# A change to a kernel

A Trainium2 kernel in raw Bass for eight cores. Each change is traced through the code before it is run; then its result is given, and at the end why.

## The reference

~~~python
import jax, jax.numpy as jnp
from jax import lax
import numpy as np
D_MODEL = 1024
BATCH = 8
SEQ = 2048
DEPTH = 1
D_MIX = D_MODEL
RET_WIDTH = D_MIX // 2
POOL_WIDTH = D_MIX - RET_WIDTH
RET_HEADS = 4
RET_HEAD_DIM = RET_WIDTH // RET_HEADS
RET_CHUNK = 128
ROPE_BASE = 10000.0
POOL_WINDOWS = (2, 4, 8, 16)
POOL_GROUPS = len(POOL_WINDOWS)
POOL_GROUP_DIM = POOL_WIDTH // POOL_GROUPS
IN_COLS = 4 * RET_WIDTH + POOL_WIDTH
N_GROUPS = 4
EXPERTS_PER_GROUP = 8
N_EXPERTS = N_GROUPS * EXPERTS_PER_GROUP
TOP_K_INNER = 2
D_EXPERT = 256
ALPHA = (2.0 * DEPTH) ** 0.25
BETA = (8.0 * DEPTH) ** -0.25
LN_EPS = 1e-5
kernel_name = "hymba_retention_pool_hiermoe_deepnorm_adaln"
def _layer_norm(x, w=None, b=None):
    xf = x.astype(jnp.float32)
    mu = jnp.mean(xf, axis=-1, keepdims=True)
    var = jnp.mean(jnp.square(xf - mu), axis=-1, keepdims=True)
    y = (xf - mu) * lax.rsqrt(var + LN_EPS)
    if w is not None:
        y = y * w.astype(jnp.float32) + b.astype(jnp.float32)
    return y.astype(x.dtype)
def _rotary(t, cos, sin):
    t1, t2 = jnp.split(t, 2, axis=-1)
    return jnp.concatenate([t1 * cos - t2 * sin, t1 * sin + t2 * cos], axis=-1)
def _retention(q, k, v):
    B, S, H, Dh = q.shape
    nc = S // RET_CHUNK
    lg = jnp.log1p(-jnp.exp2(-5.0 - jnp.arange(H, dtype=jnp.float32)))
    qc = q.reshape(B, nc, RET_CHUNK, H, Dh)
    kc = k.reshape(B, nc, RET_CHUNK, H, Dh)
    vc = v.reshape(B, nc, RET_CHUNK, H, Dh)
    i = jnp.arange(RET_CHUNK, dtype=jnp.float32)
    rel = i[:, None] - i[None, :]
    dmat = jnp.where(rel[None] >= 0, jnp.exp(jnp.maximum(rel, 0.0)[None] * lg[:, None, None]), 0.0)
    scores = jnp.einsum('bnchd,bnmhd->bnhcm', qc, kc) * dmat[None, None]
    intra = jnp.einsum('bnhcm,bnmhd->bnchd', scores, vc)
    k_decay = jnp.exp((RET_CHUNK - 1.0 - i)[None, :] * lg[:, None])
    kv = jnp.einsum('bnmhd,hm,bnmhe->nbhde', kc, k_decay, vc)
    chunk_decay = jnp.exp(RET_CHUNK * lg)[None, :, None, None]
    def step(state, kv_n):
        return state * chunk_decay + kv_n, state
    _, prev = lax.scan(step, jnp.zeros((B, H, Dh, Dh), jnp.float32), kv)
    q_decay = jnp.exp((i + 1.0)[:, None] * lg[None, :])
    cross = jnp.einsum('bnchd,nbhde,ch->bnche', qc, prev, q_decay)
    return (intra + cross).reshape(B, S, H, Dh)
def _multi_scale_pool(p):
    B, S, _ = p.shape
    pf = p.astype(jnp.float32)
    cs = jnp.concatenate([jnp.zeros((B, 1, POOL_WIDTH), jnp.float32), jnp.cumsum(pf, axis=1)], axis=1)
    t = jnp.arange(S)
    outs = []
    for g, w in enumerate(POOL_WINDOWS):
        lo_c, hi_c = g * POOL_GROUP_DIM, (g + 1) * POOL_GROUP_DIM
        csg = cs[:, :, lo_c:hi_c]
        upper = csg[:, 1:]
        lower = jnp.pad(csg[:, :S - w + 1], ((0, 0), (w - 1, 0), (0, 0)))
        count = jnp.minimum(t + 1, w).astype(jnp.float32)[None, :, None]
        outs.append((upper - lower) / count - pf[:, :, lo_c:hi_c])
    return jnp.stack(outs, axis=2)
def _hier_moe(u, w_group, b_group, w_router, b_router, w1, w3, w2):
    T = u.shape[0]
    gp = jax.nn.softmax((u @ w_group + b_group).astype(jnp.float32), axis=-1)
    g_prob, g_idx = lax.top_k(gp, 1)
    el = (u @ w_router + b_router).astype(jnp.float32).reshape(T, N_GROUPS, EXPERTS_PER_GROUP)
    sel = jnp.take_along_axis(el, g_idx[:, :, None], axis=1)[:, 0]
    top_v, top_i = lax.top_k(sel, TOP_K_INNER)
    cw = g_prob * jax.nn.softmax(top_v, axis=-1)
    within = jnp.einsum('tk,tke->te', cw, jax.nn.one_hot(top_i, EXPERTS_PER_GROUP, dtype=jnp.float32))
    gates = (jax.nn.one_hot(g_idx[:, 0], N_GROUPS, dtype=jnp.float32)[:, :, None] * within[:, None, :]).astype(u.dtype)
    y = jnp.zeros_like(u)
    for grp in range(N_GROUPS):
        h = jax.nn.silu(jnp.einsum('td,edf->tef', u, w1[grp])) * jnp.einsum('td,edf->tef', u, w3[grp])
        h = h * gates[:, grp, :, None]
        y = y + jnp.einsum('tef,efd->td', h, w2[grp])
    return y
def setup_inputs(seed: int = 0) -> dict:
    key = jax.random.key(seed)
    ks = jax.random.split(key, 24)
    D = D_MODEL
    nrm = jax.random.normal
    col_gain = jnp.concatenate([
        jnp.ones((2 * RET_WIDTH,), jnp.float32),
        jnp.full((RET_WIDTH,), BETA, jnp.float32),
        jnp.ones((RET_WIDTH,), jnp.float32),
        jnp.full((POOL_WIDTH,), BETA, jnp.float32),
    ])
    return {
        "x": nrm(ks[0], (BATCH, SEQ, D), jnp.float32),
        "c": nrm(ks[1], (BATCH, D), jnp.float32),
        "positions": jnp.broadcast_to(jnp.arange(SEQ, dtype=jnp.int32), (BATCH, SEQ)),
        "w_ada": nrm(ks[2], (DEPTH, D, 6 * D), jnp.float32) * D ** -0.5,
        "b_ada": 0.02 * nrm(ks[3], (DEPTH, 6 * D), jnp.float32),
        "w_in": nrm(ks[4], (DEPTH, D, IN_COLS), jnp.float32) * D ** -0.5 * col_gain,
        "ret_gn_w": 1.0 + 0.02 * nrm(ks[5], (DEPTH, RET_WIDTH), jnp.float32),
        "w_pool": nrm(ks[6], (DEPTH, POOL_GROUPS, POOL_GROUP_DIM, POOL_GROUP_DIM), jnp.float32) * POOL_GROUP_DIM ** -0.5,
        "pool_scale": 1.0 + 0.02 * nrm(ks[7], (DEPTH, POOL_WIDTH), jnp.float32),
        "w_out": nrm(ks[8], (DEPTH, D_MIX, D), jnp.float32) * D_MIX ** -0.5 * BETA,
        "ln1_w": 1.0 + 0.02 * nrm(ks[9], (DEPTH, D), jnp.float32),
        "ln1_b": 0.02 * nrm(ks[10], (DEPTH, D), jnp.float32),
        "w_group": nrm(ks[11], (DEPTH, D, N_GROUPS), jnp.float32) * D ** -0.5,
        "b_group": 0.01 * nrm(ks[12], (DEPTH, N_GROUPS), jnp.float32),
        "w_router": nrm(ks[13], (DEPTH, D, N_EXPERTS), jnp.float32) * D ** -0.5,
        "b_router": 0.01 * nrm(ks[14], (DEPTH, N_EXPERTS), jnp.float32),
        "w1": nrm(ks[15], (DEPTH, N_GROUPS, EXPERTS_PER_GROUP, D, D_EXPERT), jnp.float32) * D ** -0.5 * BETA,
        "w3": nrm(ks[16], (DEPTH, N_GROUPS, EXPERTS_PER_GROUP, D, D_EXPERT), jnp.float32) * D ** -0.5 * BETA,
        "w2": nrm(ks[17], (DEPTH, N_GROUPS, EXPERTS_PER_GROUP, D_EXPERT, D), jnp.float32) * D_EXPERT ** -0.5 * BETA,
        "ln2_w": 1.0 + 0.02 * nrm(ks[18], (DEPTH, D), jnp.float32),
        "ln2_b": 0.02 * nrm(ks[19], (DEPTH, D), jnp.float32),
    }
def reference(x, c, positions, w_ada, b_ada, w_in, ret_gn_w, w_pool, pool_scale, w_out,
              ln1_w, ln1_b, w_group, b_group, w_router, b_router, w1, w3, w2, ln2_w, ln2_b):
    B, S, D = x.shape
    inv_freq = ROPE_BASE ** (-jnp.arange(0, RET_HEAD_DIM, 2, dtype=jnp.float32) / RET_HEAD_DIM)
    ang = positions.astype(jnp.float32)[..., None] * inv_freq
    cos, sin = jnp.cos(ang)[:, :, None, :], jnp.sin(ang)[:, :, None, :]
    c_act = jax.nn.silu(c)
    for l in range(DEPTH):
        ada = (c_act @ w_ada[l] + b_ada[l])[:, None, :]
        shift1, scale1, gate1, shift2, scale2, gate2 = jnp.split(ada, 6, axis=-1)
        u = _layer_norm(x) * (1.0 + scale1) + shift1
        proj = u @ w_in[l]
        q, k, v, g, p = jnp.split(proj, [RET_WIDTH, 2 * RET_WIDTH, 3 * RET_WIDTH, 4 * RET_WIDTH], axis=-1)
        hs = (B, S, RET_HEADS, RET_HEAD_DIM)
        qr = _rotary(q.reshape(hs).astype(jnp.float32), cos, sin)
        kr = _rotary(k.reshape(hs).astype(jnp.float32), cos, sin) * RET_HEAD_DIM ** -0.5
        r = _retention(qr, kr, v.reshape(hs).astype(jnp.float32))
        r_mu = jnp.mean(r, axis=-1, keepdims=True)
        r_var = jnp.mean(jnp.square(r - r_mu), axis=-1, keepdims=True)
        r = ((r - r_mu) * lax.rsqrt(r_var + LN_EPS)).reshape(B, S, RET_WIDTH) * ret_gn_w[l]
        ret_out = jax.nn.silu(g) * r.astype(x.dtype)
        pooled = _multi_scale_pool(p).astype(x.dtype)
        pool_out = jnp.einsum('bsgc,gcd->bsgd', pooled, w_pool[l]).reshape(B, S, POOL_WIDTH) * pool_scale[l]
        mix = jnp.concatenate([ret_out, pool_out], axis=-1) @ w_out[l]
        x = _layer_norm(ALPHA * x + gate1 * mix, ln1_w[l], ln1_b[l])
        u2 = _layer_norm(x) * (1.0 + scale2) + shift2
        y = _hier_moe(u2.reshape(B * S, D), w_group[l], b_group[l], w_router[l], b_router[l],
                      w1[l], w3[l], w2[l]).reshape(B, S, D)
        x = _layer_norm(ALPHA * x + gate2 * y, ln2_w[l], ln2_b[l])
    return x
~~~

## The kernel

This version passes the check below. Parts that the changes do not touch are left out, as marked.

~~~python
import numpy as np
from contextlib import ExitStack
import concourse.bass as bass
import concourse.mybir as mybir
from concourse.bass_utils import run_bass_kernel_spmd
F32 = mybir.dt.float32
BF16 = mybir.dt.bfloat16
I32 = mybir.dt.int32
ALU = mybir.AluOpType
AF = mybir.ActivationFunctionType
AX = mybir.AxisListType
T = 2048
D = 1024
NT = 16
H = 4
NE = 32
ALPHA = 2.0 ** 0.25
LN_EPS = 1e-5
POOL_WINDOWS = (2, 4, 8, 16)
BIG = 1.0e9
TWO_PI = float(2.0 * np.pi)
CAP = 256
NOV = 15
NU = NE + NOV
# ... lines 25 to 30 stand in the diff
GRAN = 16
DMA_SEMS = {"sp": 24, "pool": 24}
class Prog:
# ... lines 34 to 39 stand in the diff
        self.regs = {}
    def region(self, name, off, n):
        self.reg[name] = (off, n)
    def _keys(self, name):
        r = self.reg.get(name)
        if r is None:
            return (name,)
        return range(r[0] // GRAN, (r[0] + r[1] + GRAN - 1) // GRAN)
    def _add(self, eng, fns, reads, writes, cost, mb, rank):
        if eng in ("act", "dve"):
            pr = [r for r in reads if r.startswith("pb")]
            reads = [r for r in reads if not r.startswith("pb")]
            writes = list(writes) + pr
        i = len(self.ops)
        preds = set()
        for name in reads:
            for k in self._keys(name):
# ... lines 57 to 59 left out
                s[1].append(i)
        for name in writes:
            for k in self._keys(name):
                s = self.state.setdefault(k, [None, []])
                if s[0] is not None:
                    preds.add(s[0])
                preds.update(s[1])
                self.state[k] = [i, []]
        preds.discard(i)
        self.ops.append([eng, fns, preds, cost, mb, rank])
        return i
# ... lines 71 to 79 stand in the diff
            self.bulk.append(i)
        return i
    def schedule(self):
        n = len(self.ops)
        succ = [[] for _ in range(n)]
        left = [0] * n
        for i, o in enumerate(self.ops):
            left[i] = len(o[2])
            for p in o[2]:
                succ[p].append(i)
        lat = {"pe": 0.45, "act": 0.2, "dve": 0.15, "pool": 0.25, "sp": 0.2}
# ... lines 91 to 93 left out
        for i in range(n):
            if not left[i]:
                ready[self.ops[i][0]].append(i)
# ... lines 97 to 100 left out
        while len(order) < n:
            best = None
            for e in ENGS:
# ... lines 104 to 106 left out
                c = min((self.ops[i][5] + i, i) for i in ready[e] if est[i] <= t0 + 0.02)
# ... lines 108 to 111 left out
            order.append(i)
            eng, _, _, cost, mb, _ = self.ops[i]
            self.starts[i] = (t0, cost)
            t0 = max(t0, est[i])
            if mb is None:
                free[e] = t0 + cost
# ... lines 118 to 136 left out
    def emit(self, nc, stack):
# ... lines 138 to 145 left out
        for i in order:
            eng, fns, preds, _, mb, _ = self.ops[i]
            sn = seen[eng]
            waits = {}
            need = [info[p] for p in preds]
            key = None
            if mb is not None:
                key = ("d", eng, nd[eng] % DMA_SEMS[eng])
# ... lines 154 to 168 left out
            if mb is None:
                cnt[eng] += 1
                info[i] = (eng, cnt[eng], dict(sn), len(info))
                streams[eng].append((list(waits.items()), fns, eng))
            else:
                dval[key] = dval.get(key, 0) + 16
                info[i] = (key, dval[key], dict(sn), len(info))
                streams[eng].append((list(waits.items()), fns, key))
        sems = {}
        for e in ENGS:
            sems[e] = stack.enter_context(nc.semaphore("s_" + e))
        for key in dval:
            sems[key] = stack.enter_context(nc.semaphore("d_%s_%d" % (key[1], key[2])))
# ... lines 182 to 204 left out
def _consts():
# ... lines 206 to 215 left out
    invf = (np.concatenate([inv_freq, inv_freq]) / (2 * np.pi))[:, None]
# ... lines 217 to 220 left out
    amat = np.zeros((128, 3, 4, 128), np.float64)
# ... lines 222 to 231 left out
    rcst = np.zeros((128, 288), np.float64)
    rcst[:, 0:128] = np.arange(128)[None, :]
    for k in range(2):
        for n in range(NT):
            rcst[:, 128 + k * NT + n] = k * T + n * 128 + m + 1.0
    rcst[:, 160:192] = 4096 * np.arange(32)[None, :]
    rcst[:, 192:256] = (32 * (np.arange(64) // 2) + np.arange(64) % 2)[None, :]
    rcst[:, 256:271] = np.arange(15)[None, :]
    rcst[:, 271] = m
    rcst[:, 272:279] = (CAP * np.arange(1, 8))[None, :]
    rcst[:, 279:281] = np.arange(2)[None, :]
# ... lines 243 to 246 left out
    small[:, 8:9] = invf
    f = lambda a: np.ascontiguousarray(a.astype(np.float32))
    return dict(rcst=f(rcst), tri=f(tri), ident=f(np.eye(128)), perm=f(perm), mask=f(mask.reshape(128, 512)),
                small=f(small), amat=f(amat.reshape(128, 1536))), cd
# ... lines 251 to 254 left out
def build_nc():
    consts, CD = _consts()
    nc = bass.Bass("TRN2", target_bir_lowering=False)
    def din(name, shape, dt=F32):
        return nc.dram_tensor(name, list(shape), dt, kind="ExternalInput").ap()
    x = din("x", [T, D])
    cols = din("cols", [128, 64])
    pos = din("pos", [1, T], I32)
    w_ada = din("w_ada", [128, 12 * 4096])
    w_in = din("w_in", [128, 5 * 4096])
    w_pool = din("w_pool", [128, 512])
    w_out = din("w_out", [128, 8192])
    ln1w = din("ln1w", [1, D]); ln1b = din("ln1b", [1, D])
    ln2w = din("ln2w", [1, D]); ln2b = din("ln2b", [1, D])
    wr = din("wr", [128, 288]); br = din("br", [1, 36])
    w123 = din("w123", [NE * 128, 6144])
    c_rt = din("rcst", [128, 288]); c_tri = din("tri", [128, 128])
    c_ident = din("ident", [128, 128]); c_perm = din("perm", [128, 128])
# ... lines 273 to 278 stand in the diff
    X, CAT, WO, S0 = 0, 16384, 24576, 28672
    st = ExitStack()
    with st:
        M = st.enter_context(nc.sbuf_tensor("M", [128, 50632], F32))
        RC = st.enter_context(nc.sbuf_tensor("RC", [128, 1552], F32))
        G2 = st.enter_context(nc.sbuf_tensor("G2", [128, 1024], F32))
        pps = [st.enter_context(nc.psum_tensor("pp%d" % i, [128, 1024], F32)) for i in range(4)]
# ... lines 286 to 291 left out
        def B(names, off, ncol, dt=F32, pat=None, **kw):
            for nm in (names if isinstance(names, (list, tuple)) else [names]):
                P.region(nm, off, ncol)
            v = M[:, off:off + ncol]
            if dt != F32:
                v = v.bitcast(dt)
            if pat:
                v = v.rearrange(pat, **kw)
            return v
# ... lines 301 to 305 left out
        def dve(fn, reads, writes, cost, **kw):
            return P.op("dve", fn, reads, writes, cost, **kw)
        def act(fn, reads, writes, cost, **kw):
            return P.op("act", fn, reads, writes, cost, **kw)
        def pe(fns, reads, writes, cost, **kw):
            return P.op("pe", fns, reads, writes, cost, **kw)
        ident = C(128); identb = C(64, BF16); permb = C(64, BF16)
        colsb = C(64)
        ccol, bcol, psc, gnc = colsb[:, 0:8], colsb[:, 8:56], colsb[:, 56:60], colsb[:, 60:64]
        adaCol = C(48); cbf = C(4, BF16); sm = C(16)
        vdec, epsq, invf = sm[:, 0:4], sm[:, 4:8], sm[:, 8:9]
        wr_sb = C(288).rearrange("p (k n) -> p k n", k=8)
        br_b = C(36); stat = C(256); gst_all = C(160); adaT = C(128); rcst = C(288); negh = C(4)
        wsl = {}
        for j, blk in enumerate(WORDER):
            wsl[blk] = B("win%d" % blk, X + j * 2048, 2048, BF16, "p (k n) -> p k n", k=8)
        uTb = [B(["uT%d_%d" % (i, k) for k in range(0)], X + 10240 + i * 2048, 2048, BF16, "p (k t) -> p k t", k=8) for i in range(2)]
        for i in range(2):
            for k in range(8):
                P.region("uT%d_%d" % (i, k), X + 10240 + i * 2048 + k * 256, 256)
        xn = [B("xn%d" % i, X + 14336 + i * 512, 512, BF16) for i in range(4)]
        ada = [B("ada%d" % i, (CAT + i * 2048) if i < 4 else (WO + (i - 4) * 2048), 2048, BF16, "p (k n) -> p k n", k=8) for i in range(6)]
        cat = []
        for t in range(NT):
            cat.append(B([], CAT + t * 512, 512, BF16, "p (k t) -> p k t", k=8))
            P.region("catlo%d" % t, CAT + t * 512, 256)
            P.region("cathi%d" % t, CAT + t * 512 + 256, 256)
        catall = M[:, CAT:CAT + 8192].bitcast(BF16).rearrange("p (n k t) -> p n k t", n=16, k=8)
        wout = B("wout", WO, 4096, BF16, "p (k d) -> p k d", k=8)
        for k in range(8):
            P.region("wout%d" % k, WO + k * 512, 512)
        s_ = S0
        cs_all = B([], s_, 2048); sn_all = B([], s_ + 2048, 2048)
        for b in range(4):
# ... lines 340 to 345 stand in the diff
        pooled = B([], s_ + 8448, 1024, BF16, "p (n g t) -> p n g t", n=4, g=4)
        for i in range(4):
            P.region("pooled%d" % i, s_ + 8448 + i * 256, 256)
        rt1 = [B("rt1%d" % i, s_ + 9472 + i * 512, 512) for i in range(2)]
        rt2 = [B("rt2%d" % i, s_ + 10496 + i * 512, 512) for i in range(2)]
        qb = [B("qb%d" % i, s_ + 11520 + i * 256, 256, BF16) for i in range(2)]
        qT = [B([], s_ + 12032 + i * 2048, 1024, BF16, "p (h t) -> p h t", h=4) for i in range(2)]
        krT = [B([], s_ + 13056 + i * 2048, 1024, BF16, "p (h t) -> p h t", h=4) for i in range(2)]
        for i in range(2):
            for h in range(4):
                P.region("q%d_%d" % (i, h), s_ + 12032 + i * 2048 + h * 256, 256)
                P.region("k%d_%d" % (i, h), s_ + 13056 + i * 2048 + h * 256, 256)
        NV = 6
        vt = [B("v%d" % i, s_ + 16128 + i * 256, 256, BF16) for i in range(NV)]
        kt = [B("kt%d" % i, s_ + 17664 + i * 256, 256, BF16) for i in range(2)]
        S = B("S", s_ + 18176, 512)
        prev = [B("prev%d" % i, s_ + 18688 + i * 256, 256, BF16) for i in range(2)]
        maskT = B("maskT", s_ + 19200, 512, F32, "p (h c) -> p h c", h=4)
        sT = [B("sT%d" % i, s_ + 19712 + i * 256, 256, BF16, "p (h c) -> p h c", h=4) for i in range(2)]
        sg = [B("sg%d" % i, s_ + 20224 + i * 256, 256, BF16) for i in range(2)]
# ... lines 366 to 408 stand in the diff
        act(lambda e: e.activation(out=cs_all, in_=cs_all, func=AF.Sin, scale=TWO_PI), ["cs%d" % b for b in range(4)], ["cs%d" % b for b in range(4)], 1.9)
        def ada_chunk(j):
            sl = j if j < 4 else 4 + j % 2
            bank = 6 + j % 2
            c0 = j * 4
            fns = []
            for i in range(4):
                for k in range(8):
                    fns.append(lambda e, i=i, k=k: e.matmul(pb(bank)[:, i:i + 1], lhsT=ada[sl][:, k, i * 128:(i + 1) * 128], rhs=cbf[:, k:k + 1],
                                                           start=(k == 0), stop=(k == 7)))
            pe(fns, ["cbf", "ada%d" % sl], ["pb%d" % bank], 3.6)
# ... lines 420 to 422 left out
            if addv:
                dve(lambda e: e.tensor_scalar(out=adaCol[:, c0:c0 + 4], in0=adaCol[:, c0:c0 + 4], scalar1=32.0, scalar2=None, op0=ALU.mult),
                    ["adaCol%d" % j], ["adaCol%d" % j], 0.12)
        def gate_row(j0, dst, key, mul):
# ... lines 427 to 435 left out
            act(lambda e: e.activation(out=dst, in_=pp(3), func=AF.Copy, scale=mul), ["pb6", "pb7"], [key], c_act(1024))
        def ln_tail(col0, key, eps, two=False):
            s1, s2, nm, rs = [stat[:, col0 + i:col0 + i + 1] for i in range(4)]
            dve(lambda e: e.tensor_scalar(out=nm, in0=s1, scalar1=-1.0 / 1024.0, scalar2=None, op0=ALU.mult), [key + "s1"], [key + "nm"], 0.13)
            dve(lambda e: e.scalar_tensor_tensor(out=rs, in0=s1, scalar=nm, in1=s2, op0=ALU.mult, op1=ALU.add), [key + "s1", key + "nm", key + "s2"], [key + "rs"], 0.15)
            dve(lambda e: e.tensor_scalar(out=rs, in0=rs, scalar1=1024.0 * eps, scalar2=None, op0=ALU.add), [key + "rs"], [key + "rs"], 0.13)
            P.op("pool", lambda e: e.tensor_tensor(out=rs, in0=rs, in1=negh[:, 0:1], op=ALU.pow), [key + "rs", "negh"], [key + "rs"], 0.65)
# ... lines 443 to 451 stand in the diff
            act(lambda e: e.activation(out=xn[i], in_=xb, func=AF.Copy, accum_out=stat[:, c0:c0 + 1]), [kx], ["xn%d" % i, key + "s1"], 1.25)
            nm, rs = ln_tail(c0, key, LN_EPS)
            dve(lambda e: e.tensor_scalar(out=xn[i], in0=xb, scalar1=nm, scalar2=rs, op0=ALU.add, op1=ALU.mult), [kx, key + "nm", key + "rs"], ["xn%d" % i], 0.81)
        def a1_block(b):
            u = uTb[b % 2]
            for j in range(4):
                bank = j % 2
# ... lines 459 to 471 left out
        def tok_proj(t, blk):
# ... lines 473 to 476 left out
            pe([lambda e, kc=kc: e.matmul(pb(bank), lhsT=u[:, kc, is_], rhs=wsl[blk][:, kc, :], start=(kc == 0), stop=(kc == 7)) for kc in range(8)],
               ["uT%d_%d" % (b % 2, kc) for kc in range(8)] + ["win%d" % blk], ["pb%d" % bank], 1.8)
            return bank
        def p_tile(t):
# ... lines 481 to 485 left out
            for g in range(4):
                gs = slice(g * 128, (g + 1) * 128)
                rhs = amat0[:, g, :] if t == 0 else amat[:, 0, g, :]
                fns.append(lambda e, gs=gs, rhs=rhs: e.matmul(pb(4)[:, gs], lhsT=pc[:, gs], rhs=rhs, start=True, stop=(t == 0)))
# ... lines 490 to 505 left out
        def rot(b, which, h):
# ... lines 507 to 511 left out
            bs = slice(b * 512, (b + 1) * 512)
# ... lines 513 to 518 left out
            dst = (qT if which == 0 else krT)[b % 2]
# ... lines 520 to 525 left out
        def ret_a(t):
# ... lines 527 to 540 left out
            if t < NT - 1:
# ... lines 542 to 544 left out
                dve(lambda e: e.tensor_tensor(out=kt[t % 2].rearrange("p (h d) -> p h d", h=4), in0=pbb(b0)[:, 0:512].rearrange("p (h d) -> p h d", h=4),
                                              in1=vdec.unsqueeze(2).to_broadcast([128, 4, 128]), op=ALU.mult),
                    ["pb%d" % b0, "sm"], ["kt%d" % (t % 2)], 0.69)
# ... lines 548 to 550 left out
                for h in range(4):
                    dve(lambda e, h=h: e.scalar_tensor_tensor(out=S[:, hsl[h]], in0=S[:, hsl[h]], scalar=CD[h], in1=pb(b2)[:, hsl[h]], op0=ALU.mult, op1=ALU.add),
# ... lines 553 to 556 left out
            for h in range(4):
                fns.append(lambda e, h=h: e.matmul(pb(7)[:, hsl[h]], lhsT=sT[t % 2][:, h, :], rhs=v[:, hsl[h]], start=True, stop=False))
                fns.append(lambda e, h=h: e.matmul(pb(7)[:, hsl[h]], lhsT=qr[:, h, is_], rhs=prev[t % 2][:, hsl[h]], start=False, stop=True))
# ... lines 560 to 568 left out
            dve(lambda e: e.tensor_tensor(out=gr, in0=gm.rearrange("p (h two) -> p h two", two=2)[:, :, 1], in1=epsq, op=ALU.add), gms + ["sm"], [gk + "r"], 0.15)
            P.op("pool", lambda e: e.tensor_tensor(out=gr, in0=gr, in1=negh, op=ALU.pow), [gk + "r", "negh"], [gk + "r"], 1.0)
            for h in range(4):
                dve(lambda e, h=h: e.tensor_scalar(out=rn[:, hsl[h]], in0=pb(7)[:, hsl[h]], scalar1=gm[:, 2 * h:2 * h + 1], scalar2=gr[:, h:h + 1],
                                                   op0=ALU.subtract, op1=ALU.mult), ["pb7", gk + "r"] + gms, ["rn"], 0.29)
            dve(lambda e: e.tensor_tensor(out=ro[t % 2], in0=rn, in1=sg[t % 2], op=ALU.mult), ["rn", "sg%d" % (t % 2)], ["ro%d" % (t % 2)], 0.69)
        def ret_b(t):
            hsl = [slice(h * 128, (h + 1) * 128) for h in range(4)]
            b3 = r_bank()
            pe([lambda e, h=h: e.transpose(out=pbb(b3)[:, hsl[h]], in_=ro[t % 2][:, hsl[h]], identity=identb) for h in range(4)],
# ... lines 579 to 604 stand in the diff
                if b < 3:
                    a1_tile(t + 4)
                if t % 2 == 1 and t < 16:
                    j = 4 + t // 2
                    ada_chunk(j)
                    if j + 2 < 12:
                        ada_load(j + 2)
                if b > 0:
                    v_tile(t - 4)
                    ret_a(t - 4)
                    if t - 5 >= 0:
                        ret_b(t - 5)
            pool_block(b)
# ... lines 618 to 624 stand in the diff
        sc2_b = B("sc2b", S0 + 8192, 1024); sh2_b = B("sh2b", S0 + 9216, 1024)
        junk = B("junk", S0 + 10240, 512, BF16)
        lgt_all = B([], S0 + 10752, 576, F32, "p (n c) -> p n c", n=16)
        for t in range(NT):
            P.region("lgt%d" % t, S0 + 10752 + t * 36, 36)
        P.region("lgt", S0 + 10752, 576)
        def a5_head():
            P.dma("pool", lambda e: e.dma_start(out=wout.rearrange("p k d -> p (k d)"), in_=w_out), writes=["wout"], mb=4.2)
            gate_row(4, gate_b, "gate_b", 1.0)
            for k in range(8):
                if k < 4:
                    dve(lambda e, k=k: e.scalar_tensor_tensor(out=wout[:, k, :], in0=wout[:, k, :], scalar=gnc[:, k:k + 1], in1=gate_b, op0=ALU.mult, op1=ALU.mult),
# ... lines 637 to 657 stand in the diff
                pe([lambda e, kc=kc, hh=hh: e.matmul(pb(2 * mp + hh), lhsT=cat[t][:, kc, :], rhs=wout[:, kc, hh * 512:(hh + 1) * 512],
                                                     start=(kc == 0), stop=(kc == 7)) for kc in range(8)],
                   ["catlo%d" % t, "cathi%d" % t, "wout"], [mk[hh]], 1.8)
# ... lines 661 to 667 stand in the diff
            dve(lambda e: e.scalar_tensor_tensor(out=at, in0=at, scalar=rs, in1=ln1b_b, op0=ALU.mult, op1=ALU.add, accum_out=stat[:, c2:c2 + 1]),
                ["ln1b", k1 + "rs"], [ka, k2 + "s1"], 1.32)
            act(lambda e: e.activation(out=junk, in_=at, func=AF.Square, accum_out=stat[:, c2 + 1:c2 + 2]), [ka], ["junk", k2 + "s2"], 1.25)
            nm2, rs2 = ln_tail(c2, k2, LN_EPS)
            xq = xn2[i]
            kx = "xn2%d" % i
            dve(lambda e: e.scalar_tensor_tensor(out=xq, in0=at, scalar=nm2, in1=sc2_b, op0=ALU.add, op1=ALU.mult), [ka, "sc2b", k2 + "nm"], [kx], 1.24)
            dve(lambda e: e.scalar_tensor_tensor(out=xq, in0=xq, scalar=rs2, in1=sh2_b, op0=ALU.mult, op1=ALU.add), ["sh2b", k2 + "rs"], [kx], 1.24)
            P.dma("pool", lambda e: e.dma_start(out=u2d[t * 128:(t + 1) * 128, :], in_=xq), reads=[kx], writes=["u2d%d" % t], mb=0.5)
            for hf in range(2):
                pe([lambda e, kc=kc: e.transpose(out=pb(2 + kc // 4)[:, (kc % 4) * 128:(kc % 4 + 1) * 128], in_=xq[:, kc * 128:(kc + 1) * 128], identity=ident)
                    for kc in range(hf * 4, hf * 4 + 4)], [kx, "ident"], ["pb%d" % (2 + hf)], 0.8)
            act(lambda e: e.activation(out=u2f[i].rearrange("p k t -> p (k t)"), in_=pp(1), func=AF.Copy), ["pb2", "pb3"], ["u2f%d" % i], c_act(1024))
            pe([lambda e, kc=kc: e.matmul(pb(4)[:, 0:36], lhsT=u2f[i][:, kc, :], rhs=wr_sb[:, kc, :], start=(kc == 0), stop=(kc == 7)) for kc in range(8)],
               ["u2f%d" % i, "wr"], ["pb4"], 2.6)
            dve(lambda e: e.tensor_tensor(out=lgt_all[:, t, :], in0=pb(4)[:, 0:36], in1=br_b, op=ALU.add), ["pb4", "brb"], ["lgt%d" % t], 0.19)
        wbase = [S0 + 12080, S0 + 15152, CAT, CAT + 3072, CAT + 6144, CAT + 9216, S0 + 18224]
        wflat = [B("w%d" % i, o, 3072, BF16) for i, o in enumerate(wbase)]
# ... lines 686 to 688 left out
        ug = [B("ug%d" % i, S0 + i * 512, 512, BF16) for i in range(2 * NUG)]
        IX = S0 + 4096
        gidx = B([], IX, 96, I32); sidx = B([], IX + 96, 96, I32); gslot = B([], IX + 192, 96); widx = B("widx", IX + 288, 16, I32)
        for nm, off in (("gidx", 0), ("sidx", 96), ("gslot", 192)):
            P.region(nm + "sta", IX + off, 64)
            P.region(nm + "ovr", IX + off + 64, 32)
        uTg = [B([], S0 + 4400 + i * 1024, 1024, BF16, "p (k t) -> p k t", k=8) for i in range(2)]
        for i in range(2):
            for a in range(2):
                P.region("uTg%d%d" % (i, a), S0 + 4400 + i * 1024 + a * 512, 512)
        hT = [B("hT%d" % i, S0 + 6448 + i * 256, 256, BF16, "p (c t) -> p c t", c=2) for i in range(2)]
        s_t = [B("s_t%d" % i, S0 + 6960 + i * 512, 512) for i in range(2)]
        yst = [B("yst%d" % i, S0 + 7984 + i * 1024, 1024) for i in range(4)]
        seq = list(range(11))
        rest = list(range(11, NE))
        ov = list(range(NE, NU))
# ... lines 705 to 720 left out
        def sg_(off, ncol, dt=F32):
            v = M[:, Q + off:Q + off + ncol]
            return v.bitcast(dt) if dt != F32 else v
        def onehot(c0, n, table, ps, first, last, cc):
            i = cc % 2
            cs = slice(c0, c0 + 4)
# ... lines 727 to 798 left out
        def slots_out(n, ps, c0, key, off):
# ... lines 800 to 804 left out
            cs = slice(c0, c0 + n)
# ... lines 806 to 814 left out
        def route_over():
# ... lines 816 to 824 left out
            def dw(fn, rd=(), cost=0.6, wr=("rW",)):
                dve(fn, ["rW"] + list(rd), list(wr), cost)
# ... lines 827 to 830 left out
            dm(lambda e: e.tensor_tensor(out=cmp7, in0=totS.unsqueeze(2).to_broadcast([128, 32, 7]),
                                         in1=thr7.unsqueeze(1).to_broadcast([128, 32, 7]), op=ALU.is_gt), ["rcst"], 0.4)
            dm(lambda e: e.tensor_reduce(out=cpad[0][:, 16:48], in_=cmp7, axis=AX.X, op=ALU.add), (), 0.4)
            dm(lambda e: e.tensor_copy(out=ovn, in_=cpad[0][:, 16:48]))
            for i, s in enumerate((1, 2, 4, 8, 16)):
# ... lines 836 to 838 left out
            dm(lambda e: e.tensor_tensor(out=obase, in0=incl, in1=ovn, op=ALU.subtract))
            bo = lambda ap_: ap_.unsqueeze(1).to_broadcast([128, 15, 32])
            i15 = io15.unsqueeze(2).to_broadcast([128, 15, 32])
            dw(lambda e: e.tensor_tensor(out=ow1, in0=i15, in1=bo(obase), op=ALU.is_ge), ["rcst", "rg"])
            dw(lambda e: e.tensor_tensor(out=ow2, in0=i15, in1=bo(incl), op=ALU.is_lt), ["rcst", "rg"])
            dw(lambda e: e.tensor_tensor(out=ow1, in0=ow1, in1=ow2, op=ALU.mult))
            dw(lambda e: e.tensor_tensor(out=ow2, in0=ow1, in1=bo(obase), op=ALU.mult), ["rg"])
            dw(lambda e: e.tensor_reduce(out=wob[:, 0:15], in_=ow2, axis=AX.X, op=ALU.add))
            dw(lambda e: e.tensor_tensor(out=ow1, in0=ow1, in1=bo(ep1), op=ALU.mult), ["rcst"])
            dw(lambda e: e.tensor_reduce(out=weo[:, 0:15], in_=ow1, axis=AX.X, op=ALU.add))
            dw(lambda e: e.tensor_tensor(out=wob[:, 0:15], in0=io15, in1=wob[:, 0:15], op=ALU.subtract), ["rcst"], 0.16)
            dw(lambda e: e.tensor_scalar(out=wz[:, 0:15], in0=weo[:, 0:15], scalar1=16.0, scalar2=-15.0, op0=ALU.mult, op1=ALU.add), (), 0.16)
            dw(lambda e: e.tensor_tensor(out=wob[:, 0:15], in0=wob[:, 0:15], in1=wz[:, 0:15], op=ALU.add), (), 0.16)
            dw(lambda e: e.scalar_tensor_tensor(out=iotaO.rearrange("p (o x) -> p o x", x=2), in0=wob[:, 0:15].unsqueeze(2).to_broadcast([128, 15, 2]), scalar=2.0,
                                                in1=io2.unsqueeze(1).to_broadcast([128, 15, 2]), op0=ALU.mult, op1=ALU.add), ["rcst"], 0.2, ["iotaO"])
            dw(lambda e: e.tensor_scalar(out=wz[:, 0:15], in0=weo[:, 0:15], scalar1=0.5, scalar2=1.0e6, op0=ALU.is_lt, op1=ALU.mult), (), 0.2)
            dw(lambda e: e.tensor_scalar(out=weo[:, 0:15], in0=weo[:, 0:15], scalar1=-1.0, scalar2=128.0, op0=ALU.add, op1=ALU.mult), (), 0.2)
            dw(lambda e: e.scalar_tensor_tensor(out=weo[:, 0:15], in0=weo[:, 0:15], scalar=pcol, in1=wz[:, 0:15], op0=ALU.add, op1=ALU.add), ["rcst"], 0.2)
            dve(lambda e: e.tensor_copy(out=widx[:, 0:15], in_=weo[:, 0:15]), ["rW"], ["widx"], 0.2)
            for c in range(8):
                onehot(c * 4, NHO, iotaO, 7, c == 0, c == 7, c)
            slots_out(NHO, 7, 64, "ovr", S0 + 9264)
        def load_w(s):
            if s >= NU:
# ... lines 863 to 876 stand in the diff
            a5(2 * i)
            a5(2 * i + 1)
        ret_b(15)
        for s in range(2):
            load_w(s)
        route_head()
        route_group(0)
        for t in range(8, NT):
# ... lines 885 to 896 left out
        slots_out(NHI, 5, 0, "sta", S0 + 9008)
        for i in range(2 * NUG):
            P.op("pool", lambda e, i=i: e.memset(ug[i], 0.0), [], ["ug%d" % i], 0.4)
        def gather(s):
# ... lines 901 to 903 left out
            for tt in range(2):
                b_ = (s % NUG) * 2 + tt
                col = u * 2 + tt
                P.dma("pool", lambda e, b_=b_, col=col: e.indirect_dma_start(
                    out=ug[b_], out_offset=None, in_=u2d, in_offset=bass.IndirectOffsetOnAxis(ap=gidx[:, col:col + 1], axis=0),
                    bounds_check=P.regs["bt"], oob_is_err=False),
                    reads=["gidx" + ("sta" if u < NE else "ovr")] + ["u2d%d" % n for n in range(NT)], writes=["ug%d" % b_], mb=0.15, cost=1.05)
# ... lines 911 to 926 left out
        def stage1(s):
            sl = s % NSLOT
# ... lines 929 to 936 left out
        def stage2(s):
            sl = s % NSLOT
            pr = s % 2
            u = seq[s]
            for tt in range(2):
# ... lines 942 to 951 left out
                P.dma("pool", lambda e, yb=yb, col=col: e.indirect_dma_start(
                    out=ytok, out_offset=bass.IndirectOffsetOnAxis(ap=sidx[:, col:col + 1], axis=0), in_=yst[yb], in_offset=None,
                    bounds_check=P.regs["by"], oob_is_err=False),
                    reads=["sidx" + ("sta" if u < NE else "ovr"), "yst%d" % yb], writes=["ytok_%d_%d" % (s, tt)], mb=0.3, cost=1.05)
# ... lines 956 to 977 left out
        for n in range(NT):
            P.dma("pool", lambda e, n=n: e.dma_start(out=acc[n], in_=ytok[n * 128:(n + 1) * 128, :], accum_op=ALU.add),
                  reads=ally, writes=["acc%d" % n])
        for n in range(NT):
# ... lines 982 to 985 left out
            k1 = "F%d" % n
# ... lines 987 to 999 left out
def kernel(x, c, positions, w_ada, b_ada, w_in, ret_gn_w, w_pool, pool_scale, w_out,
# ... lines 1001 to 1010 left out
    shared = dict(
        w_ada=f(rows(w_ada[0], 12)).reshape(128, 12 * 4096), w_in=f(win).reshape(128, 5 * 4096),
        w_pool=f(np.asarray(w_pool[0]).transpose(1, 0, 2)).reshape(128, 512),
        w_out=f(np.asarray(w_out[0]).reshape(8, 128, D).transpose(1, 0, 2)).reshape(128, 8192),
        ln1w=f(ln1_w[0])[None, :], ln1b=f(ln1_b[0])[None, :], ln2w=f(ln2_w[0])[None, :], ln2b=f(ln2_b[0])[None, :],
        wr=f(np.concatenate([np.asarray(w_router[0]), np.asarray(w_group[0])], axis=1).reshape(8, 128, 36).transpose(1, 0, 2)).reshape(128, 288),
        br=f(np.concatenate([np.asarray(b_router[0]), np.asarray(b_group[0])]))[None, :],
        w123=f(np.concatenate([
# ... lines 1019 to 1035 left out
~~~

## The check

Each version is built for the chip and then run in the instruction-level simulator with its race detector on. The run must end, and the outputs must be finite and agree with the reference within bounds. A version can fail by a data race, a semaphore race, a deadlock, NaN or inf, wrong values, a read of memory that it has not written, or a refusal by the build. The simulator fills memory that was never written with NaN and refuses most reads of bytes that still belong to an earlier tile.

## Change 1, to the kernel above

~~~diff
--- before.py
+++ after.py
@@ -25,6 +25,7 @@
 NHI = 64
 NHO = 2 * NOV
 NSLOT = 7
+STAGED = [u for u in range(6, NE) if u % 3]
 NUG = 4
 WORDER = (4, 1, 0, 2, 3)
 ENGS = ("pe", "act", "dve", "pool", "sp")
@@ -34,6 +35,7 @@
     def __init__(self):
         self.ops = []
         self.bulk = []
+        self.stg = []
         self.reg = {}
         self.state = {}
         self.bounds = []
@@ -71,9 +73,10 @@
     def op(self, eng, fn, reads=(), writes=(), cost=0.3, rank=0.0):
         fns = fn if isinstance(fn, list) else [fn]
         return self._add(eng, fns, reads, writes, cost, None, rank)
-    def dma(self, eng, fn, reads=(), writes=(), mb=0.5, cost=None, rank=0.0, chain=0):
+    def dma(self, eng, fn, reads=(), writes=(), mb=0.5, cost=None, rank=0.0, chain=0, after=()):
         c = cost if cost is not None else (0.45 if eng == "sp" else 0.7)
         i = self._add(eng, [fn], reads, writes, c, mb, rank)
+        self.ops[i][2].update(after)
         if chain:
             if len(self.bulk) >= chain:
                 self.ops[i][2].add(self.bulk[-chain])
@@ -273,6 +276,7 @@
     c_mask = din("mask", [128, 512]); c_small = din("small", [128, 16]); c_amat = din("amat", [128, 1536])
     out = nc.dram_tensor("out", [T, D], F32, kind="ExternalOutput").ap()
     u2d = nc.dram_tensor("u2d", [T, D], BF16, kind="Internal").ap()
+    wbf = nc.dram_tensor("wbf", [len(STAGED) * 128, 6144], BF16, kind="Internal").ap()
     ytok = nc.dram_tensor("ytok", [2 * T, D], F32, kind="Internal").ap()
     P = Prog()
     P.bounds += [("bw", NE * 128 - 1), ("bt", T - 1), ("by", 2 * T - 1)]
@@ -340,6 +344,7 @@
             P.region("cs%d" % b, s_ + b * 512, 512)
             P.region("sn%d" % b, s_ + 2048 + b * 512, 512)
         xin = [B("xin%d" % i, s_ + 4096 + i * 1024, 1024) for i in range(2)]
+        xie = [B("xie%d" % i, s_ + 12032 + i * 1024, 1024) for i in range(4)]
         amat = B("amat", s_ + 6144, 1024, F32, "p (k g t) -> p k g t", k=2, g=4)
         wpool = B("wpool", s_ + 7168, 256, BF16, "p (g d) -> p g d", g=4)
         ptok = [B("ptok%d" % i, s_ + 7424 + i * 512, 512) for i in range(2)]
@@ -366,43 +371,50 @@
         ro = [B("ro%d" % i, s_ + 20736 + i * 256, 256, BF16) for i in range(2)]
         rn = B("rn", s_ + 21248, 512)
         amat0 = B("amat0", s_ + 21248, 512, F32, "p (g t) -> p g t", g=4)
-        permf = B("permf", s_ + 11520, 128)
-        t_posi = B("posi", s_ + 9472, 512, I32); t_posf = B("posf", s_ + 9984, 512)
+        t_posi = B("posi", s_ + 9472, 512, I32)
         t_rr = B("rr", s_ + 10496, 512); t_nf = B("nf", s_ + 11008, 512)
         gate_b = G2[:, 0:1024]
         def ada_load(j):
             sl = j if j < 4 else 4 + j % 2
-            P.dma("pool", lambda e: e.dma_start(out=ada[sl].rearrange("p k n -> p (k n)"), in_=w_ada[:, j * 4096:(j + 1) * 4096]),
+            P.dma("pool", lambda e: e.dma_start(out=ada[sl].rearrange("p k n -> p (k n)"), in_=w_ada[:, j * 4096:(j + 1) * 4096], max_dma_last_dim=1024),
                   writes=["ada%d" % sl], mb=2.0, chain=2)
         def win_load(blk):
             j = WORDER.index(blk)
-            P.dma("pool", lambda e: e.dma_start(out=wsl[blk].rearrange("p k n -> p (k n)"), in_=w_in[:, j * 4096:(j + 1) * 4096]),
+            P.dma("pool", lambda e: e.dma_start(out=wsl[blk].rearrange("p k n -> p (k n)"), in_=w_in[:, j * 4096:(j + 1) * 4096], max_dma_last_dim=1024),
                   writes=["win%d" % blk], mb=2.0, chain=2)
+        def x_buf(t):
+            return (xie[t], "xie%d" % t) if t < 4 else (xin[t % 2], "xin%d" % (t % 2))
         def x_load(t):
-            P.dma("sp", lambda e: e.dma_start(out=xin[t % 2], in_=x[t * 128:(t + 1) * 128, :]), writes=["xin%d" % (t % 2)])
+            xb, kx = x_buf(t)
+            P.dma("sp", lambda e: e.dma_start(out=xb, in_=x[t * 128:(t + 1) * 128, :]), writes=[kx])
         P.op("pool", lambda e: e.memset(negh, -0.5), [], ["negh"], 0.1)
         P.dma("sp", lambda e: e.dma_start(out=colsb, in_=cols), writes=["colsb"], mb=0.03)
-        for j in range(4):
+        for j in (0, 2):
             ada_load(j)
         P.dma("sp", lambda e: e.dma_start(out=ident, in_=c_ident), writes=["ident"], mb=0.06)
         P.dma("sp", lambda e: e.dma_start(out=sm, in_=c_small), writes=["sm"], mb=0.01)
         P.op("act", lambda e: e.activation(out=cbf, in_=ccol, func=AF.Silu), ["colsb"], ["cbf"], 1.5)
         dve(lambda e: e.tensor_copy(out=identb, in_=ident), ["ident"], ["identb"], 0.23)
+        for t in range(4):
+            x_load(t)
+        ada_load(1)
+        ada_load(3)
+        early = P.bulk[-1]
         win_load(4)
-        win_load(2)
+        posi = cs_all.bitcast(I32)
+        P.dma("sp", lambda e: e.dma_start(out=posi, in_=pos.partition_broadcast(128)), writes=["cs%d" % b for b in range(4)], mb=1.0)
         for b in range(4):
             bs = slice(b * 512, (b + 1) * 512)
-            P.dma("sp", lambda e, bs=bs: e.dma_start(out=t_posi, in_=pos[:, bs].partition_broadcast(128)), writes=["posi"], mb=0.25)
-            dve(lambda e: e.tensor_copy(out=t_posf, in_=t_posi), ["posi"], ["posf"], 0.43)
-            for dst, key, off in ((sn_all, "sn%d" % b, 0.0), (cs_all, "cs%d" % b, 0.25)):
+            dve(lambda e, bs=bs: e.tensor_copy(out=sn_all[:, bs], in_=posi[:, bs]), ["cs%d" % b], ["sn%d" % b], 0.43)
+            for dst, key, off in ((cs_all, "cs%d" % b, 0.25), (sn_all, "sn%d" % b, 0.0)):
                 d_ = dst[:, bs]
-                dve(lambda e, off=off: e.tensor_scalar(out=t_rr, in0=t_posf, scalar1=invf[:, 0:1], scalar2=off, op0=ALU.mult, op1=ALU.add),
-                    ["posf", "sm"], ["rr"], 0.49)
-                dve(lambda e: e.tensor_copy(out=t_posi, in_=t_rr), ["rr", "posf"], ["posi"], 0.43)
+                dve(lambda e, off=off, bs=bs: e.tensor_scalar(out=t_rr, in0=sn_all[:, bs], scalar1=invf[:, 0:1], scalar2=off, op0=ALU.mult, op1=ALU.add),
+                    ["sn%d" % b, "sm"], ["rr"], 0.49)
+                dve(lambda e: e.tensor_copy(out=t_posi, in_=t_rr), ["rr"], ["posi"], 0.43)
                 dve(lambda e: e.tensor_copy(out=t_nf, in_=t_posi), ["posi"], ["nf"], 0.43)
-                dve(lambda e: e.tensor_tensor(out=t_rr, in0=t_rr, in1=t_nf, op=ALU.subtract), ["rr", "nf"], ["rr"], 0.69)
+                dve(lambda e: e.tensor_tensor(out=t_rr, in0=t_rr, in1=t_nf, op=ALU.subtract), ["nf"], ["rr"], 0.69)
                 dve(lambda e: e.tensor_single_scalar(out=t_nf, in_=t_rr, scalar=0.5, op=ALU.is_gt), ["rr"], ["nf"], 0.43)
-                dve(lambda e: e.tensor_tensor(out=t_rr, in0=t_rr, in1=t_nf, op=ALU.subtract), ["rr", "nf"], ["rr"], 0.69)
+                dve(lambda e: e.tensor_tensor(out=t_rr, in0=t_rr, in1=t_nf, op=ALU.subtract), ["nf"], ["rr"], 0.69)
                 dve(lambda e: e.tensor_single_scalar(out=t_nf, in_=t_rr, scalar=-0.5, op=ALU.is_lt), ["rr"], ["nf"], 0.43)
                 dve(lambda e, d_=d_: e.tensor_tensor(out=d_, in0=t_rr, in1=t_nf, op=ALU.add), ["rr", "nf"], [key], 0.69)
         act(lambda e: e.activation(out=sn_all, in_=sn_all, func=AF.Sin, scale=TWO_PI), ["sn%d" % b for b in range(4)], ["sn%d" % b for b in range(4)], 3.2)
@@ -443,9 +455,9 @@
             return nm, rs
         def a1_tile(t):
             i = t % 4
-            xb = xin[t % 2]
-            kx = "xin%d" % (t % 2)
-            x_load(t)
+            xb, kx = x_buf(t)
+            if t >= 4:
+                x_load(t)
             c0 = (t % 16) * 4
             key = "A%d" % t
             act(lambda e: e.activation(out=xn[i], in_=xb, func=AF.Square, accum_out=stat[:, c0 + 1:c0 + 2]), [kx], ["xn%d" % i, key + "s2"], 1.25)
@@ -579,26 +591,38 @@
                ["ro%d" % (t % 2), "identb"], ["pb%d" % b3], 0.5)
             act(lambda e: e.activation(out=cat[t][:, 0:4, :], in_=pbb(b3)[:, 0:512].rearrange("p (h t) -> p h t", h=4), func=AF.Copy),
                 ["pb%d" % b3], ["catlo%d" % t], 0.62)
-        for j in range(4):
+        for j in (0, 2, 1, 3):
             ada_chunk(j)
         for t in range(4):
             a1_tile(t)
-        P.dma("sp", lambda e: e.dma_start(out=amat0, in_=c_amat[:, 0:512]), writes=["amat0"], mb=0.25)
-        P.dma("sp", lambda e: e.dma_start(out=amat.rearrange("p k g t -> p (k g t)"), in_=c_amat[:, 512:1536]), writes=["amat"], mb=0.5)
-        P.dma("pool", lambda e: e.dma_start(out=wpool.rearrange("p g d -> p (g d)"), in_=w_pool), writes=["wpool"], mb=0.25)
+        late = [P.bulk[2]]
+        P.dma("pool", lambda e: e.dma_start(out=permb, in_=c_perm), writes=["permb"], mb=0.06)
+        P.dma("pool", lambda e: e.dma_start(out=wpool.rearrange("p g d -> p (g d)"), in_=w_pool), writes=["wpool"], mb=0.25, after=late)
+        P.dma("sp", lambda e: e.dma_start(out=amat0, in_=c_amat[:, 0:512]), writes=["amat0"], mb=0.25, after=late)
+        P.dma("sp", lambda e: e.dma_start(out=amat.rearrange("p k g t -> p (k g t)"), in_=c_amat[:, 512:1536]), writes=["amat"], mb=0.5, after=late)
         a1_block(0)
         win_load(1)
         win_load(0)
+        win_load(2)
         win_load(3)
-        P.dma("sp", lambda e: e.dma_start(out=permf, in_=c_perm), writes=["permf"], mb=0.06)
-        dve(lambda e: e.tensor_copy(out=permb, in_=permf), ["permf"], ["permb"], 0.23)
-        P.dma("sp", lambda e: e.dma_start(out=maskT.rearrange("p h c -> p (h c)"), in_=c_mask), writes=["maskT"], mb=0.25)
+        lastw = [P.bulk[-2]]
+        P.dma("sp", lambda e: e.dma_start(out=maskT.rearrange("p h c -> p (h c)"), in_=c_mask), writes=["maskT"], mb=0.25, after=[early])
         P.op("pool", lambda e: e.memset(S, 0.0), [], ["S"], 0.5)
         ada_load(4)
         ada_load(5)
+        def stage_w():
+            i = len(P.stg)
+            if i >= len(STAGED):
+                return
+            u = STAGED[i]
+            P.stg.append(P.dma("pool", lambda e: e.dma_start(out=wbf[i * 128:(i + 1) * 128, :], in_=w123[u * 128:(u + 1) * 128, :], max_dma_last_dim=1024), writes=["wb%d" % u], mb=4.2))
+            if i:
+                P.ops[P.stg[-1]][2].add(P.stg[-2])
         for b in range(4):
             for i in range(4):
                 t = b * 4 + i
+                if t >= 4:
+                    stage_w()
                 p_tile(t)
                 rot(b, 1, i)
                 rot(b, 0, i)
@@ -618,7 +642,7 @@
             if b < 3:
                 a1_block(b + 1)
         acc = [B("acc%d" % t, X + t * 1024, 1024) for t in range(NT)]
-        xin2 = [B("xin2%d" % i, S0 + i * 1024, 1024) for i in range(2)]
+        xin2 = [B("xin2%d" % i, o, 1024) for i, o in enumerate((S0, S0 + 1024, S0 + 15152, S0 + 16176))]
         xn2 = [B("xn2%d" % i, S0 + 2048 + i * 1024, 1024) for i in range(2)]
         u2f = [B("u2f%d" % i, S0 + 4096 + i * 1024, 1024, F32, "p (k t) -> p k t", k=8) for i in range(2)]
         ln1w_b = B("ln1w", S0 + 6144, 1024); ln1b_b = B("ln1b", S0 + 7168, 1024)
@@ -637,21 +661,21 @@
                         ["gate_b", "colsb"], ["wout%d" % k], 1.2)
                 else:
                     dve(lambda e, k=k: e.tensor_tensor(out=wout[:, k, :], in0=wout[:, k, :], in1=gate_b, op=ALU.mult), ["gate_b"], ["wout%d" % k], 1.2)
-            P.dma("sp", lambda e: e.dma_start(out=ln1w_b, in_=ln1w.partition_broadcast(128)), writes=["ln1w"])
-            P.dma("sp", lambda e: e.dma_start(out=ln1b_b, in_=ln1b.partition_broadcast(128)), writes=["ln1b"])
+            P.dma("sp", lambda e: e.dma_start(out=ln1w_b, in_=ln1w.partition_broadcast(128)), writes=["ln1w"], after=lastw)
+            P.dma("sp", lambda e: e.dma_start(out=ln1b_b, in_=ln1b.partition_broadcast(128)), writes=["ln1b"], after=lastw)
             act(lambda e: e.activation(out=ln1w_b, in_=ln1w_b, func=AF.Copy, scale=32.0), ["ln1w"], ["ln1w"], c_act(1024))
             gate_row(8, sc2_b, "sc2b", 1.0)
             gate_row(6, sh2_b, "sh2b", 1.0)
             gate_row(10, gate_b, "gate_b", 1.0 / ALPHA)
-            P.dma("sp", lambda e: e.dma_start(out=rcst, in_=c_rt), writes=["rcst"], mb=0.13)
-            P.dma("sp", lambda e: e.dma_start(out=wr_sb.rearrange("p k n -> p (k n)"), in_=wr), writes=["wr"], mb=0.15)
-            P.dma("sp", lambda e: e.dma_start(out=br_b, in_=br.partition_broadcast(128)), writes=["brb"], mb=0.02)
+            P.dma("sp", lambda e: e.dma_start(out=rcst, in_=c_rt), writes=["rcst"], mb=0.13, after=lastw)
+            P.dma("sp", lambda e: e.dma_start(out=wr_sb.rearrange("p k n -> p (k n)"), in_=wr), writes=["wr"], mb=0.15, after=lastw)
+            P.dma("sp", lambda e: e.dma_start(out=br_b, in_=br.partition_broadcast(128)), writes=["brb"], mb=0.02, after=lastw)
         def a5(t):
             i = t % 2
-            xb = xin2[i]
+            xb = xin2[t % 4]
             at = acc[t]
             ka = "acc%d" % t
-            P.dma("sp", lambda e: e.dma_start(out=xb, in_=x[t * 128:(t + 1) * 128, :]), writes=["xin2%d" % i])
+            P.dma("sp", lambda e: e.dma_start(out=xb, in_=x[t * 128:(t + 1) * 128, :]), writes=["xin2%d" % (t % 4)])
             mp = 3 if (t >= 8 and t % 2) else 0
             mk = ["pb%d" % (2 * mp), "pb%d" % (2 * mp + 1)]
             for hh in range(2):
@@ -661,7 +685,7 @@
             c1, c2 = 64 + t * 4, 128 + t * 4
             k1, k2 = "L%d" % t, "M%d" % t
             dve(lambda e: e.scalar_tensor_tensor(out=at, in0=xb, scalar=ALPHA, in1=pp(mp), op0=ALU.mult, op1=ALU.add, accum_out=stat[:, c1:c1 + 1]),
-                ["xin2%d" % i] + mk, [ka, k1 + "s1"], 1.32)
+                ["xin2%d" % (t % 4)] + mk, [ka, k1 + "s1"], 1.32)
             act(lambda e: e.activation(out=junk, in_=at, func=AF.Square, accum_out=stat[:, c1 + 1:c1 + 2]), [ka], ["junk", k1 + "s2"], 1.25)
             nm, rs = ln_tail(c1, k1, LN_EPS)
             dve(lambda e: e.scalar_tensor_tensor(out=at, in0=at, scalar=nm, in1=ln1w_b, op0=ALU.add, op1=ALU.mult), ["ln1w", k1 + "nm"], [ka], 1.24)
@@ -863,14 +887,18 @@
                 return
             u = seq[s]
             sl = s % NSLOT
-            if u < NE:
-                P.dma("pool", lambda e: e.dma_start(out=wflat[sl], in_=w123[u * 128:(u + 1) * 128, :]), writes=["w%d" % sl], mb=3.1)
+            if u in STAGED:
+                i = STAGED.index(u)
+                P.dma("sp", lambda e: e.dma_start(out=wflat[sl], in_=wbf[i * 128:(i + 1) * 128, :]), reads=["wb%d" % u], writes=["w%d" % sl], mb=1.6)
+            elif u < NE:
+                P.dma("pool", lambda e: e.dma_start(out=wflat[sl], in_=w123[u * 128:(u + 1) * 128, :], max_dma_last_dim=1024), writes=["w%d" % sl], mb=3.1)
             else:
                 P.dma("pool", lambda e: e.indirect_dma_start(
                     out=wflat[sl], out_offset=None, in_=w123, in_offset=bass.IndirectOffsetOnAxis(ap=widx[:, u - NE:u - NE + 1], axis=0),
                     bounds_check=P.regs["bw"], oob_is_err=False), reads=["widx"], writes=["w%d" % sl], mb=0.6, cost=1.05)
         a5_head()
         for i in range(4):
+            stage_w()
             v_tile(12 + i)
             ret_a(12 + i)
             ret_b(11 + i)
~~~

### Trace

1. The diff, hunk by hunk.
   - `STAGED` lists experts; `self.stg` is a list; `dma` gains `after`, which adds predecessors.
   - `wbf` is a new DRAM scratch, bf16, `len(STAGED)*128` rows.
   - `xie` is four fp32 buffers at `s_+12032`.
   - `permf` and `posf` go; `permb` is loaded by a pool DMA.
   - The ada loads are reordered, and the weight loads get `max_dma_last_dim=1024`.
   - Positions land in `cs_all`, viewed as int32.
   - `a1_tile` takes `x_buf(t)`; constants get `after` edges; `win_load(2)` moves.
   - `stage_w` copies w123 rows to wbf and is called in two loops.
   - `xin2` grows from two to four buffers, the new ones at `S0+15152` and `S0+16176`; `a5` indexes by `t % 4`.
   - `load_w` reads `wbf` on SP for staged experts.

2. Do the `after` edges point forward and close a cycle? The bulk order is ada0, ada2, ada1, ada3, win4, win1, win0, win2, win3. `late` is `P.bulk[2]` = ada1. `early` is `P.bulk[-1]`, taken after `ada_load(3)`, so ada3. `lastw` is `P.bulk[-2]` = win2. Each is an index created before its user, and `stage_w` adds only `P.stg[-2]`. All edges point backwards in trace order, so the graph has no cycle.

3. Is the position work intact? The DMA writes cs0..cs3. For each b, `tensor_copy(out=sn_all[:, bs], in_=posi[:, bs])` runs before the cs slice is overwritten. The loop then does cs first and sn second, so sn still holds the positions for both passes. Dropping "rr" from some read lists loses nothing, because `_add` takes the last writer as a predecessor for each write too. This is ordered.

4. `xie` spans `s_+12032` to `s_+16128`, exactly qT and krT for both halves. Tiles 0..3 are consumed in `a1_tile(0..3)`, traced before `rot(0, ...)` writes q0 and k0, and the regions share 16-word keys. The same bytes serve two names, with tracked write-after-read order. From t=4 on, `xin` is used and `x_load(t)` remains.

5. `permb` is filled from fp32 `c_perm` by `P.dma("pool", ...)`. The Trainium skill's page "DMA: Bandwidth & Descriptors" ties a cast during DMA to SWDGE, and this is issued from GpSimd. The staged loads on SP go bf16 to bf16, with no cast. `wflat[sl]` is 6144 bf16 wide, matching wbf. The operands are legal.

6. Is every wbf row written before it is read? `range(6, 32)` has 26 members. The multiples of 3 are 6, 9, ..., 30, nine of them. So `STAGED` has 17 entries: 7, 8, 10, 11, 13, 14, 16, 17, 19, 20, 22, 23, 25, 26, 28, 29, 31. Calls to `stage_w`: the block loop calls it for t = 4..15, twelve times, and the a5 loop calls it four times. That gives 16. The first call stages index 0 (u=7), the twelfth index 11 (u=23), the last index 15 (u=29). Index 16 (u=31) needs a seventeenth call. The left-out parts are untouched by the change, so they cannot call the new function. `load_w` for u=31 takes `wbf[16*128:17*128]`, and key "wb31" has no writer. Those rows are never written before `load_w` reads them. This is a fault late in the run; the other places come next.

7. The new `xin2` buffers. In words relative to S0: xin22 = 15152..16176, xin23 = 16176..17200. What lives there while a5 runs? `krT[1]` starts at 13056+2048 = 15104 and ends at 16128, with k1_0 at 15104..15360 and k1_3 at 15872..16128. v0..v3 are at 16128..17152. The old `xin2` stayed within S0..S0+2048, below every q and k buffer.

8. Are those k values still needed? Block 3 has b%2 = 1, and `dst = (qT if which == 0 else krT)[b % 2]`, so `rot(3, 1, h)` leaves the keys of tiles 12..15 in krT[1]. The b=3 loop runs ret_a(8..11), and the final loop runs ret_a(12+i). By hand:
   - i=0: v_tile(12), ret_a(12), ret_b(11), a5(0), a5(1). These use xin20 and xin21 at S0, harmless.
   - i=1: v_tile(13), ret_a(13), ret_b(12), a5(2), a5(3). a5(2) issues the load of x tile 2 into 15152..16176.
   - i=2: ret_a(14) uses krT[1] for its tile.
   - i=3: ret_a(15) does the same.
   The key-selecting lines of ret_a are left out, but `rot` has no other destination for block 3.

9. Does region tracking prevent this? `_keys` orders the a5(2) DMA after ret_a(13)'s reads of k1_h, and ret_a(14)'s reads after the DMA as last writer. That removes a race but fixes the sequence "x overwrites k, then ret_a(14) reads k". Nothing rewrites k1 in between. The content is lost on every schedule.

10. What does the overwritten k look like? x is fp32 normal data, read as bf16 in pairs. The high halves are ordinary bf16 values. The low halves are the low 16 mantissa bits, close to uniform, so the eight exponent bits are all ones about once in 256. Over words 15152..16128, that is 976 words × 128 partitions, about 125,000 low halves and some 490 NaN or inf patterns. They enter the score matmul of tiles 14 and 15, where a NaN anywhere in a key's 128-deep contraction spoils all of that key's scores. The causal mask does not help, since NaN times 0 is NaN. So `sT`, then pb7, `rn` and `cat` carry NaN. In ret_a(14), `kt` is built from the transposed k, so `S` is poisoned for tile 15 as well.

11. Do the v buffers add to it? v12 in v0 was used by ret_a(12) and v13 in v1 by ret_a(13), both before a5(2) and a5(3). v_tile(14) writes v2 (16640..16896) after a5(3)'s read, in tracked order. The v side survives.

12. A second effect of the same buffers. `wbase[1]` is S0+15152, and `load_w(1)` is traced before the `for t in range(8, NT)` loop. If that loop calls a5(t), as the `t >= 8` branch in a5 indicates, a5(10) and a5(11) write x over the weights in w1 before the expert stage reads them. The loop body is left out, and steps 8 to 10 do not depend on it.

13. Weighing. Two independent faults stand. The earlier is x tile 2 overwriting krT[1] before ret_a(14): dependency-ordered, so no race, and certain on every schedule. Its low fp32 halves read as bf16 should give NaN or inf in the scores, well before routing. The never-written wbf rows of expert 31 come much later, in the expert phase. Finite wrong values are unlikely with hundreds of non-finite patterns. The expected first failure is NaN or inf on the way.

Verdict before the run: it produces NaN or inf (chance of passing: 3 in 100).

### Result

The version produced NaN or inf.

~~~text
NonfiniteError: pp3 has 129 nan elements, 0.19683837890625%
~~~

## Trying a fix

Steps 7 to 10 found it. pp3 holds pb6 and pb7; 129 is 0.19683837890625% of 65,536, the transposed keys of tile 14, half of them low x halves (about 127 NaNs expected). The two buffers need dead words; step 6's missing call is mended too.

~~~diff
--- before.py
+++ after.py
@@ -622,5 +622,5 @@
             for i in range(4):
                 t = b * 4 + i
-                if t >= 4:
+                if t >= 3:
                     stage_w()
                 p_tile(t)
@@ -643,5 +643,5 @@
                 a1_block(b + 1)
         acc = [B("acc%d" % t, X + t * 1024, 1024) for t in range(NT)]
-        xin2 = [B("xin2%d" % i, o, 1024) for i, o in enumerate((S0, S0 + 1024, S0 + 15152, S0 + 16176))]
+        xin2 = [B("xin2%d" % i, o, 1024) for i, o in enumerate((S0, S0 + 1024, X + 14336, X + 15360))]
         xn2 = [B("xn2%d" % i, S0 + 2048 + i * 1024, 1024) for i in range(2)]
         u2f = [B("u2f%d" % i, S0 + 4096 + i * 1024, 1024, F32, "p (k t) -> p k t", k=8) for i in range(2)]
~~~

X+14336 to X+16384 held xn, dead after a1_block(3), and becomes acc14 and acc15. Tiles 14 and 15 use those same buffers, so their first a5 operation runs elementwise in place, and w1 is no longer touched. Thirteen calls plus four stage all 17 experts. The remaining risk is left-out routing scratch in those words, or a fault in the expert phase that the NaN hid; neither looks likely. Chance of passing: 83 in 100.

The patched version passed the check.

The pass bears out the cure: the key overwrite is gone and four x buffers remain. Naming the tile-14 transpose rests on the left-out bank choice, and that `xn` is dead rests on `a1_block`'s left-out lines. The `t >= 3` hunk was not tested alone; cutting `STAGED` to 16 would mend that too. In `a5`, the loads of x tiles 2 and 3 now wait for `xn`'s last reads. The patched version was not run on a chip.

## Why change 1 failed

The rule comes from the code: `_add`, through `_keys`, orders accesses to shared words but does not keep their contents alive. Before the change, both `xin2` buffers lay in S0 to S0 + 2048, below every q and k buffer, so no x load reached the keys.

A chip would be harmed too: the same ordered overwrite loses the keys (not run).

The trace in hindsight. Steps 7 to 9 decided it, by overlaying `xin22` on `krT[1]` and placing `a5(2)` before `ret_a(14)`.

Step 10 is false in "some 490 NaN or inf patterns. They enter the score matmul of tiles 14 and 15": that count covers the overwritten words of all four tiles of the block. Tiles 14 and 15 together hold about 256.

Step 11's v slots and step 12's loop body rest on left-out lines. The failing result bears on the key overwrite only.

Step 6's unwritten row block for u=31 was not reached by the failing run. The patched version removes both it and step 12's overlap with w1. No run showed either fault by itself.

To carry over. When a change adds buffers at hand-picked offsets, list every tensor on those words and check in the trace that what either one holds is read for the last time before the other is written over it; dependency tracking turns such an overlap into an ordered loss, not a race.
